# A change to a kernel

A Trainium2 kernel in Tile. Each change is traced through the code before it is run; then its result is given, and at the end why.

## The reference

~~~python
import math
import jax, jax.numpy as jnp
from jax import lax
import numpy as np
D_MODEL = 1024
BATCH = 1
SEQ = 1024
DEPTH = 1
PLE_DIM = 256
NORM_EPS = 1e-6
S5_WIDTH = 512
S5_GROUP = 16
S5_GROUPS = S5_WIDTH // S5_GROUP
S5_STATE = 64
S5_DT_MIN = 1e-3
S5_DT_MAX = 1e-1
LRU_WIDTH = 1280
LRU_HEADS = 10
LRU_HEAD_DIM = LRU_WIDTH // LRU_HEADS
LRU_C = 8.0
CONV_WIDTH = 4
IN_SPLITS = (
    S5_WIDTH,
    2 * S5_WIDTH,
    2 * S5_WIDTH + LRU_WIDTH,
    2 * S5_WIDTH + 2 * LRU_WIDTH,
    2 * S5_WIDTH + 2 * LRU_WIDTH + D_MODEL,
)
IN_COLS = 2 * S5_WIDTH + 2 * LRU_WIDTH + 2 * D_MODEL
kernel_name = 'hybrid_s5_rglru_gated_parallel'
def rms_norm(x, g):
    xf = x.astype(jnp.float32)
    y = xf * lax.rsqrt(jnp.mean(xf * xf, axis=-1, keepdims=True) + NORM_EPS)
    return (y * g.astype(jnp.float32)).astype(x.dtype)
def _linear_combine(e1, e2):
    a1, b1 = e1
    a2, b2 = e2
    return (a1 * a2, a2 * b1 + b2)
def s5_ssm(u, a_re, a_im, log_dt, b_re, b_im, c_re, c_im, d_skip):
    f32 = jnp.float32
    bsz, seqlen, _ = u.shape
    uf = u.astype(f32)
    ug = uf.reshape(bsz, seqlen, S5_GROUPS, S5_GROUP)
    lam = lax.complex(a_re.astype(f32), a_im.astype(f32))
    dt = jnp.exp(log_dt.astype(f32))[:, None]
    a_bar = jnp.exp(lam * dt)
    zoh = (a_bar - 1.0) / lam
    b = lax.complex(b_re.astype(f32), b_im.astype(f32))
    b_bar = zoh[..., None] * b
    bu = lax.complex(jnp.einsum('blgc,gnc->lbgn', ug, jnp.real(b_bar)),
                     jnp.einsum('blgc,gnc->lbgn', ug, jnp.imag(b_bar)))
    a_seq = jnp.broadcast_to(a_bar[None, None], (seqlen, 1, S5_GROUPS, S5_STATE))
    _, states = lax.associative_scan(_linear_combine, (a_seq, bu), axis=0)
    y = (jnp.einsum('lbgn,gcn->blgc', jnp.real(states), c_re.astype(f32))
         - jnp.einsum('lbgn,gcn->blgc', jnp.imag(states), c_im.astype(f32)))
    y = y.reshape(bsz, seqlen, S5_WIDTH) + d_skip.astype(f32) * uf
    return y.astype(u.dtype)
def causal_depthwise_conv(x, w, b):
    y = lax.conv_general_dilated(
        x, w[:, None, :].astype(x.dtype), window_strides=(1,),
        padding=[(CONV_WIDTH - 1, 0)],
        dimension_numbers=('NWC', 'WIO', 'NWC'),
        feature_group_count=x.shape[-1])
    return y + b
def rg_lru(x, w_a, b_a, w_x, b_x, lam):
    f32 = jnp.float32
    bsz, seqlen, _ = x.shape
    xf = x.astype(f32)
    xh = xf.reshape(bsz, seqlen, LRU_HEADS, LRU_HEAD_DIM)
    r = jax.nn.sigmoid(jnp.einsum('blhi,hij->blhj', xh, w_a.astype(f32)).reshape(bsz, seqlen, LRU_WIDTH)
                       + b_a.astype(f32))
    i = jax.nn.sigmoid(jnp.einsum('blhi,hij->blhj', xh, w_x.astype(f32)).reshape(bsz, seqlen, LRU_WIDTH)
                       + b_x.astype(f32))
    log_a = -LRU_C * r * jax.nn.softplus(-lam.astype(f32))
    a = jnp.exp(log_a)
    mult = jnp.sqrt(-jnp.expm1(2.0 * log_a))
    _, h = lax.associative_scan(_linear_combine, (a, mult * (i * xf)), axis=1)
    return h.astype(x.dtype)
def setup_inputs(seed: int = 0) -> dict:
    key = jax.random.key(seed)
    ks = jax.random.split(key, 32)
    f32 = jnp.float32
    def nrm(k, shape, scale):
        return jax.random.normal(k, shape, f32) * scale
    L, D, G, N, C, HD = DEPTH, D_MODEL, S5_GROUPS, S5_STATE, S5_GROUP, LRU_HEAD_DIM
    x = nrm(ks[0], (BATCH, SEQ, D), 1.0)
    p = nrm(ks[1], (DEPTH, BATCH, SEQ, PLE_DIM), 1.0)
    g_pre = 1.0 + nrm(ks[2], (L, D), 0.05)
    w_in = nrm(ks[3], (L, D, IN_COLS), D ** -0.5)
    s5_a_re = -0.5 + nrm(ks[4], (L, G, N), 0.01)
    s5_a_im = math.pi * jnp.arange(N, dtype=f32)[None, None, :] + nrm(ks[5], (L, G, N), 0.01)
    s5_log_dt = jax.random.uniform(ks[6], (L, G), f32, math.log(S5_DT_MIN), math.log(S5_DT_MAX))
    s5_b_re = nrm(ks[7], (L, G, N, C), C ** -0.5)
    s5_b_im = nrm(ks[8], (L, G, N, C), C ** -0.5)
    s5_c_re = nrm(ks[9], (L, G, C, N), N ** -0.5)
    s5_c_im = nrm(ks[10], (L, G, C, N), N ** -0.5)
    s5_d = nrm(ks[11], (L, S5_WIDTH), 1.0)
    w_glu = nrm(ks[12], (L, S5_WIDTH, 2 * S5_WIDTH), S5_WIDTH ** -0.5)
    w_bs = nrm(ks[13], (L, S5_WIDTH, D), S5_WIDTH ** -0.5)
    conv_w = nrm(ks[14], (L, CONV_WIDTH, LRU_WIDTH), CONV_WIDTH ** -0.5)
    conv_b = nrm(ks[15], (L, LRU_WIDTH), 0.01)
    lru_w_a = nrm(ks[16], (L, LRU_HEADS, HD, HD), HD ** -0.5)
    lru_b_a = nrm(ks[17], (L, LRU_WIDTH), 0.01)
    lru_w_x = nrm(ks[18], (L, LRU_HEADS, HD, HD), HD ** -0.5)
    lru_b_x = nrm(ks[19], (L, LRU_WIDTH), 0.01)
    a_c = jax.random.uniform(ks[20], (L, LRU_WIDTH), f32, 0.9, 0.999)
    sig = a_c ** (1.0 / LRU_C)
    lru_lambda = jnp.log(sig) - jnp.log1p(-sig)
    w_bl = nrm(ks[21], (L, LRU_WIDTH, D), LRU_WIDTH ** -0.5)
    w_out = nrm(ks[22], (L, D, D), D ** -0.5)
    g_post = 1.0 + nrm(ks[23], (L, D), 0.05)
    w_ple = nrm(ks[24], (L, PLE_DIM, D), PLE_DIM ** -0.5)
    w_ple_gate = nrm(ks[25], (L, D, D), D ** -0.5)
    return {
        'x': x, 'p': p, 'g_pre': g_pre, 'w_in': w_in,
        's5_a_re': s5_a_re, 's5_a_im': s5_a_im, 's5_log_dt': s5_log_dt,
        's5_b_re': s5_b_re, 's5_b_im': s5_b_im, 's5_c_re': s5_c_re, 's5_c_im': s5_c_im,
        's5_d': s5_d, 'w_glu': w_glu, 'w_bs': w_bs,
        'conv_w': conv_w, 'conv_b': conv_b,
        'lru_w_a': lru_w_a, 'lru_b_a': lru_b_a, 'lru_w_x': lru_w_x, 'lru_b_x': lru_b_x,
        'lru_lambda': lru_lambda, 'w_bl': w_bl, 'w_out': w_out, 'g_post': g_post,
        'w_ple': w_ple, 'w_ple_gate': w_ple_gate,
    }
def reference(x, p, g_pre, w_in, s5_a_re, s5_a_im, s5_log_dt, s5_b_re, s5_b_im,
              s5_c_re, s5_c_im, s5_d, w_glu, w_bs, conv_w, conv_b,
              lru_w_a, lru_b_a, lru_w_x, lru_b_x, lru_lambda, w_bl, w_out, g_post,
              w_ple, w_ple_gate):
    for i in range(DEPTH):
        h = rms_norm(x, g_pre[i])
        proj = h @ w_in[i]
        s5_x, s5_g, lru_x, lru_g, gate_s, gate_l = jnp.split(proj, IN_SPLITS, axis=-1)
        y_s = s5_ssm(s5_x, s5_a_re[i], s5_a_im[i], s5_log_dt[i], s5_b_re[i], s5_b_im[i],
                     s5_c_re[i], s5_c_im[i], s5_d[i])
        glu_a, glu_b = jnp.split(jax.nn.gelu(y_s) @ w_glu[i], 2, axis=-1)
        y_s = glu_a * jax.nn.sigmoid(glu_b) * jax.nn.silu(s5_g)
        z_s = y_s @ w_bs[i]
        c = causal_depthwise_conv(lru_x, conv_w[i], conv_b[i])
        y_l = rg_lru(c, lru_w_a[i], lru_b_a[i], lru_w_x[i], lru_b_x[i], lru_lambda[i])
        z_l = (y_l * jax.nn.silu(lru_g)) @ w_bl[i]
        merged = jax.nn.sigmoid(gate_s) * z_s + jax.nn.sigmoid(gate_l) * z_l
        x = x + rms_norm(merged @ w_out[i], g_post[i])
        x = x + (p[i] @ w_ple[i]) * jax.nn.sigmoid(x @ w_ple_gate[i])
    return x
_drawn_inputs = setup_inputs
def setup_inputs(seed=0):
    import zlib
    import numpy as np
    out = dict(_drawn_inputs(seed))
    spreads = {}
    factors = {'s5_a_re': 200.0,
     'lru_b_a': 40.976,
     'lru_b_x': 25.912,
     's5_a_im': 29.096,
     's5_log_dt': 31.104,
     's5_b_re': 40.144,
     's5_b_im': 40.672,
     's5_c_re': 40.568,
     's5_c_im': 39.968}
    for name, (base, spread) in spreads.items():
        noise = np.random.default_rng([zlib.crc32(name.encode()), seed]).standard_normal(out[name].shape)
        drawn = base * np.exp(spread * noise) if base else spread * noise
        out[name] = __import__('jax').numpy.asarray(drawn.astype(out[name].dtype))
    for name, factor in factors.items():
        out[name] = (out[name] * factor).astype(out[name].dtype)
    return out
~~~

## The kernel

This version passes the check below. Parts that the changes do not touch are left out, as marked.

~~~python
import math
from contextlib import ExitStack
import concourse.bass as bass
import concourse.tile as tile
from concourse import mybir
from concourse._compat import with_exitstack
from concourse.masks import make_identity
F32 = mybir.dt.float32
F32R = mybir.dt.float32r
I32 = mybir.dt.int32
AF = mybir.ActivationFunctionType
ALU = mybir.AluOpType
PSUM = bass.MemoryType.PSUM
DRAM = bass.MemoryType.DRAM
P = 128
NT = 1024
HT = 512
ND = 8
NS = 4
NL = 10
EPS = 1e-6
MAGIC = 12582912.0
# ... lines 23 to 25 left out
TWO_PI = (6.28125, 0.0019340515136718750, 1.2552365660667419e-06, -4.6957524e-10)
CPAR = (("g_pre", 8), ("g_post", 8), ("lam", 10), ("b_a", 10), ("b_x", 10), ("conv_b", 10), ("conv_w", 40))
SPAR = (("a_re", 16), ("a_im", 16), ("log_dt", 16), ("d_skip", 32),
        ("b_re", 256), ("b_im", 256), ("c_re", 256), ("c_im", 256))
PARTS = ("A11", "S2", "A12", "S3", "S1", "A22", "S4")
# ... lines 31 to 33 left out
    def chunk(names):
        first = len(blocks)
        blocks.extend(names)
        return (first, len(names))
    def cut(c):
        for o in range(0, c[1], 4):
            quads.append(("plain", c, o, min(4, c[1] - o)))
    def col(name, m, ks):
        return [(name, k, m) for k in ks]
    def plain(names):
        for o in range(0, len(names), 8):
            cut(chunk(names[o:o + 8]))
    def pairs(name, rows, nk, gates=None, parts=PARTS):
        h = nk // 2
        lo, hi = range(h), range(h, nk)
        c0 = chunk([b for ks in (lo, hi) for r in rows for b in col(name, r[0], ks)])
        c1 = chunk([b for ks in (lo, hi) for r in rows for b in col(name, r[1], ks)])
        for n, part in enumerate(parts):
            quads.append((part, c0, c1, 4))
            if n == 0 and gates is not None:
                plain([("w_a", gates, 0), ("w_x", gates, 0)])
# ... lines 55 to 79 left out
        for _ in range(2):
# ... lines 81 to 83 left out
BLOCKS, QUADS = weight_plan()
class Weights:
    RING = 6
    RAW = 4
    def __init__(self, ctx, tc, src):
        self.nc = tc.nc
        self.src = src
        self.rawp = ctx.enter_context(tc.tile_pool(name="wraw", bufs=self.RAW))
        self.tmp = ctx.enter_context(tc.tile_pool(name="wtmp", bufs=1))
        self.ring = ctx.enter_context(tc.tile_pool(name="wring", bufs=self.RING))
# ... lines 94 to 98 left out
        self.done = []
        self.sums = {}
        self.pos = 0
    def load(self, c):
        if c[1] == 2:
            t = self.tmp.tile([P, 2 * P], F32, tag="rawg", name=f"wraw{self.loads}")
        else:
            t = self.rawp.tile([P, 8 * P], F32, tag="raw", name=f"wraw{self.loads}")
        self.loads += 1
        self.nc.sync.dma_start(t[:, :c[1] * P], self.src[:, c[0] * P:(c[0] + c[1]) * P])
        return t
    def fetch(self, upto):
        while self.fetched <= min(upto, len(QUADS) - 1):
            q = QUADS[self.fetched]
            need = 2 if q[0] == "A11" else 1 if q[0] == "plain" and q[2] == 0 else 0
            small = need == 1 and q[1][1] == 2
            live = self.live[small] = [i for i in self.live[small] if i >= len(self.done)]
            if need + len(live) > (1 if small else self.RAW):
                return
            if need:
                last = self.fetched + (6 if need == 2 else 1 if q[1][1] > 4 else 0)
                last += need == 2 and self.fetched + 1 < len(QUADS) and QUADS[self.fetched + 1][0] == "plain"
                live += [last] * need
                self.raws[self.fetched] = [self.load(c) for c in q[1:1 + need]]
# ... lines 123 to 125 left out
    def sum(self, upto):
        G = self.nc.gpsimd
        while len(self.ready) <= min(upto, len(QUADS) - 1):
            i = len(self.ready)
            self.fetch(i)
            q = QUADS[i]
            s = self.sums
            def add(name, a, b, op, into=None):
                if into is None:
                    s[name] = self.tmp.tile([P, HT], F32, tag=name, name=f"w{name}_{i}")
                else:
                    s[name] = s[into]
                G.tensor_tensor(s[name], s[a], s[b], op)
            if q[0] == "plain":
                _, c, o, n = q
                self.ready.append((self.raws[i][0][:, o * P:(o + n) * P], n))
                continue
            if q[0] == "A11":
                r0, r1 = self.raws[i]
                s.update(A11=r0[:, :HT], A12=r0[:, HT:], A21=r1[:, :HT], A22=r1[:, HT:])
            elif q[0] == "S2":
                add("S1", "A21", "A22", ALU.add)
                add("S2", "S1", "A11", ALU.subtract)
            elif q[0] == "S3":
                add("S3", "A11", "A21", ALU.subtract, "A21")
            elif q[0] == "S4":
                add("S4", "A12", "S2", ALU.subtract, "S2")
            self.ready.append((s[q[0]], 4))
    def make(self, upto):
        nc = self.nc
        while len(self.done) <= min(upto, len(QUADS) - 1):
            i = len(self.done)
            self.sum(i)
            src, n = self.ready[i]
            t = self.ring.tile([P, 2, 4, P], F32R, tag="q", name=f"wq{i}")
            hi = t[:, 0].rearrange("p b m -> p (b m)")[:, :n * P]
            lo = t[:, 1].rearrange("p b m -> p (b m)")[:, :n * P]
            nc.scalar.activation(hi, src, AF.Copy)
            nc.gpsimd.tensor_tensor(lo, src, hi.bitcast(F32), ALU.subtract)
            self.done.append(t)
    def next(self):
        self.make(self.pos)
        t = self.done[self.pos]
        n = QUADS[self.pos][3]
        self.pos += 1
        return [(t[:, 0, b, :], t[:, 1, b, :]) for b in range(n)]
    def ahead(self):
        n = self.pos + self.RING - 2
        self.make(n)
        self.fetch(n + 8)
        self.sum(n + 2)
# ... lines 177 to 186 left out
):
    nc = tc.nc
    V, S, G, T = nc.vector, nc.scalar, nc.gpsimd, nc.tensor
    const = ctx.enter_context(tc.tile_pool(name="const", bufs=1))
    dram = ctx.enter_context(tc.tile_pool(name="dram", bufs=1, space=DRAM))
    pp = ctx.enter_context(tc.tile_pool(name="pp", bufs=6, space=PSUM))
    px = ctx.enter_context(tc.tile_pool(name="px", bufs=2, space=PSUM))
    W = Weights(ctx, tc, w)
    pages = ctx.enter_context(tc.tile_pool(name="pages", bufs=1))
    page_pool = {i: pages for i in range(14)}
    def page(i, name, dt=F32R):
        return page_pool[i].tile([P, 2 * NT], dt, tag=f"pg{i}", name=name)
    ple_d = dram.tile([ND, P, NT], F32, name="ple_d")
    sgl_d = dram.tile([ND, P, NT], F32, name="sgl_d")
    sgs_d = dram.tile([ND, P, NT], F32, name="sgs_d")
    sil_d = dram.tile([NS, P, NT], F32, name="sil_d")
    ms_d = dram.tile([ND, P, NT], F32, name="ms_d")
    yl_d = dram.tile([NL, P, NT], F32, name="yl_d")
    u_d = dram.tile([NS, 8, 16, 8, P], F32, name="u_d")
    y_d = dram.tile([NS, 8, 16, 8, P], F32, name="y_d")
    def cst(shape, name, value=None, dt=F32):
        t = const.tile(shape, dt, name=name)
        if value is not None:
            V.memset(t, value)
        return t
# ... lines 212 to 225 left out
    HALF = [slice(0, HT), slice(HT, NT)]
    def split(hi, lo, src, eng=None):
        S.activation(hi, src, AF.Copy)
        (eng or V).tensor_tensor(lo, src, hi.bitcast(F32), ALU.subtract)
    def three(ps, wb, xb, start, stop, more=False):
        (wh, wl), (xh, xl) = wb, xb
        T.matmul(ps, wh, xh, start=start, stop=False, skip_group_check=more)
        T.matmul(ps, wh, xl, start=False, stop=False, skip_group_check=more)
        T.matmul(ps, wl, xh, start=False, stop=stop, skip_group_check=more)
    def bank(name):
        return pp.tile([P, HT], F32, tag="pp", name=name)
    bg = []
    def tick():
        for g in list(bg):
            if next(g, bg) is bg:
                bg.remove(g)
    def drain():
        while bg:
            tick()
    def plain(nk, rhs, name, halves=(0, 1), wblocks=None):
        ps = {h: bank(f"ps_{name}_{h}") for h in halves}
        k = 0
        while k < nk:
            if wblocks is None:
                W.ahead()
            for wb in (wblocks or W.next()):
                for h in halves:
                    three(ps[h], wb, rhs(k, h), k == 0, k == nk - 1)
                k += 1
            if wblocks is None:
                tick()
        return ps
    def two(nk, rhs, name):
        ps = [[bank(f"ps_{name}{t}_{h}") for h in range(2)] for t in range(2)]
        for k0 in range(0, nk, 4):
            W.ahead()
            wb = W.next()
            if k0 + 4 <= nk:
                W.ahead()
                wb += W.next()
            n = len(wb) // 2
            for k in range(k0, k0 + n):
                for t in range(2):
                    for h in range(2):
                        three(ps[t][h], wb[t * n + k - k0], rhs(k, h), k == 0, k == nk - 1)
                if k % 2:
                    tick()
        return ps
    def strassen(ops, kh, npr, pool, name, dest, done, early_12=False):
        rng = range(npr)
        def run(op, banks, start):
            W.ahead()
            q = W.next()
            for i in rng:
                for k in range(kh):
                    three(banks[i], q[i * kh + k], ops[op](k), start and k == 0, k == kh - 1, not start)
            tick()
        def banks(n):
            return [bank(f"{name}{n}{i}") for i in rng]
        xs = banks("X")
        run("B11", xs, True)
        u2 = pool if isinstance(pool, list) else [
            pool.tile([P, HT], F32, tag=f"u2{i}", name=f"{name}u2{i}", bufs=2 if npr == 1 else 1) for i in rng]
        for i in rng:
            S.activation(u2[i], xs[i], AF.Copy)
        ys = banks("Y")
        run("T2", ys, True)
        for i in rng:
            V.tensor_tensor(u2[i], u2[i], ys[i], ALU.add)
        run("B21", xs, False)
        for i in rng:
            done(i, "11", xs[i])
        mid = [("T3", banks("Z"), "21", "T4"), ("T1", banks("W"), "12", "B22")]
        if early_12:
            mid.reverse()
        c22 = [dest(i, "22") for i in rng]
        for n, (op, bs, _, _) in enumerate(mid):
            run(op, bs, True)
            for i in rng:
                V.tensor_tensor(c22[i], c22[i] if n else u2[i], bs[i], ALU.add)
                if n:
                    done(i, "22", c22[i])
        for n, (_, bs, which, op) in enumerate(mid):
            run(op, bs, False)
            for i in rng:
                c = dest(i, which)
                c = u2[i] if n and c is None else c
                V.tensor_tensor(c, u2[i], bs[i], ALU.add)
                done(i, which, c)
    def build_ops(q, ops, lo_eng):
        q11, q12, q21, q22 = q
        split(*ops["B11"], q11, lo_eng())
        split(*ops["B22"], q22, lo_eng())
        yield
        V.tensor_tensor(q11, q12, q11, ALU.subtract)
        V.tensor_tensor(q12, q22, q12, ALU.subtract)
        V.tensor_tensor(q22, q22, q11, ALU.subtract)
        split(*ops["T2"], q22, lo_eng())
        yield
        split(*ops["B21"], q21, lo_eng())
        V.tensor_tensor(q21, q21, q22, ALU.subtract)
        split(*ops["T3"], q12, lo_eng())
        yield
        split(*ops["T1"], q11, lo_eng())
        split(*ops["T4"], q21, lo_eng())
        yield
    def tok_rstd(pool, ssq, n, name, res, diag=None):
        nch = n // P
        ps = px.tile([P, HT], F32, tag="px", name=f"pst_{name}")
# ... lines 335 to 337 left out
        v = pool.tile([P, 4, ND], F32, tag="rs", name=f"rs_{name}")
# ... lines 339 to 346 left out
        if diag is None:
            diag = pool.tile([P, nch * P], F32, tag="diag", name=f"diag_{name}")
        diag = diag.rearrange("p (c t) -> p c t", c=nch)
        for h in range(n // HT):
            pb = px.tile([P, HT], F32, tag="px", name=f"psb_{name}_{h}")
# ... lines 352 to 355 left out
            for c in range(4):
                cc = 4 * h + c
                T.matmul(pb[:, c * P:(c + 1) * P], ones, diag[:, cc, :], start=True, stop=True)
            res.append(pb)
        yield
    def pexp(take, src, n, name):
        x0, kf, q, e, m1 = (take(n) for _ in range(5))
        si = take(n).bitcast(I32)
        V.tensor_scalar(x0, src, -87.3, 89.0, ALU.max, ALU.min)
        V.tensor_scalar(kf, x0, LOG2E, MAGIC, ALU.mult, ALU.add)
        V.tensor_scalar(kf, kf, MAGIC, None, ALU.subtract)
        V.scalar_tensor_tensor(x0, kf, -LN2_HI, x0, ALU.mult, ALU.add)
        V.scalar_tensor_tensor(x0, kf, -LN2_LO, x0, ALU.mult, ALU.add)
# ... lines 369 to 375 left out
        V.tensor_tensor(m1, q, sc, ALU.mult)
        V.tensor_scalar(q, sc, 0.5, None, ALU.subtract)
        V.tensor_tensor(m1, m1, q, ALU.add)
        V.tensor_scalar(m1, m1, 2.0, None, ALU.mult)
        return e, m1
    def quarter(t):
        return t.rearrange("p (k n) -> p k n", n=HT)
    tc.swap_default_side()
    s5x = ExitStack()
    sk = s5x.enter_context(tc.tile_pool(name="sk", bufs=1))
    pctx = ExitStack()
    pro = pctx.enter_context(tc.tile_pool(name="pro", bufs=1))
    xt = pro.tile([P, ND, NT], F32, name="xt")
    sdp = page(9, "sdp", F32)
    ssq = sdp[:, :NT]
    pf = page(2, "pf", F32).rearrange("p (k n) -> p k n", k=2)
    p_hi = page(3, "p_hi").rearrange("p (k n) -> p k n", k=2)
    p_lo = page(6, "p_lo").rearrange("p (k n) -> p k n", k=2)
    sqs = page(7, "sqs", F32).rearrange("p (k n) -> p k n", k=2)
    nc.sync.dma_start(pf[:, 0, :], p[0:P, :])
    nc.sync.dma_start(pf[:, 1, :], p[P:2 * P, :])
    W.make(0)
    nc.sync.dma_start(cp_t, cpar)
    for k in range(2):
        nc.sync.dma_start(xt[:, k, :], x[k * P:(k + 1) * P, :])
    W.make(2)
    for k in range(2, ND):
        nc.sync.dma_start(xt[:, k, :], x[k * P:(k + 1) * P, :])
    for k in range(2):
        split(p_hi[:, k, :], p_lo[:, k, :], pf[:, k, :])
# ... lines 406 to 412 left out
    cc = sk.tile([P, 3, 256], F32, name="cc")
    bb = sk.tile([P, 2, 256], F32, name="bb")
    dd = sk.tile([16, 32, 16], F32, name="dd")
    r8 = sk.tile([P, 16], F32, name="r8")
    sinp = sk.tile([P, 128], F32, name="sinp")
    cosp = sk.tile([P, 128], F32, name="cosp")
    pw = sk.tile([P, 2, 9, 16], F32, name="pw")
    toep = sk.tile([P, 4, P], F32, name="toep")
    G.memset(toep, 0.0)
    sps = [page(4 + j, f"sp{j}", F32) for j in range(2)]
    spo = [0, 0]
    def take(n):
        j = 0 if spo[0] + n <= 2 * NT else 1
        spo[j] += n
        assert spo[j] <= 2 * NT
        return sps[j][:, spo[j] - n:spo[j]]
    pt = take(sum(n for _, n in SPAR))
    nc.sync.dma_start(pt, spar)
    pv = {}
    o = 0
# ... lines 433 to 435 left out
    def small(n, name):
        return take(n)
    ex_in = small(26, "ex_in")
    V.tensor_copy(ex_in[:, 0:16], pv["log_dt"])
    V.scalar_tensor_tensor(ex_in[:, 16:26], cp["lam"], -1.0, cp["lam"], ALU.mult, ALU.min)
    ex1, _ = pexp(take, ex_in, 26, "a")
    dt = ex1[:, 0:16]
# ... lines 443 to 467 left out
    V.tensor_scalar(kq, ph, 1.0 / (2.0 * math.pi), MAGIC, ALU.mult, ALU.add)
    V.tensor_scalar(kq, kq, MAGIC, None, ALU.subtract)
    for c in TWO_PI:
        V.scalar_tensor_tensor(ph, kq, -c, ph, ALU.mult, ALU.add)
    V.tensor_scalar(ph, ph, 3.1415925, -3.1415925, ALU.min, ALU.max)
    S.activation(sn, ph, AF.Sin, scale=0.5)
    S.activation(cs, ph, AF.Sin, scale=-0.5, bias=halfpi)
# ... lines 475 to 512 left out
    def g16(t):
        return t.rearrange("p (i c) -> p i c", i=16)
# ... lines 515 to 549 left out
    for _ in tok_rstd(pro, ssq, NT, "pre", rb, sdp[:, NT:]):
# ... lines 551 to 556 left out
    def hplain(k, h):
        hi, lo = hq[f"B{1 + k // 4}{1 + h}"]
        return hi[:, k % 4, :], lo[:, k % 4, :]
    for m in range(NS):
        ps = plain(ND, hplain, f"u{m}")
        for h in range(2):
            up = pro.tile([P, 8, 64], F32, tag=f"up{h}", name=f"up{h}_{m}")
# ... lines 564 to 570 left out
    def alt():
        cnt[0] += 1
        return G if cnt[0] % 3 == 0 else V
# ... lines 574 to 588 left out
    ev = s5x.enter_context(tc.tile_pool(name="ev", bufs=2))
    wk = s5x.enter_context(tc.tile_pool(name="wk", bufs=1))
# ... lines 591 to 594 left out
    def s5_table(hb):
        i0 = 2 * hb
        tt = wk.tile([P, 2, 2, P], F32, tag="tt", name=f"tt{hb}", bufs=2)
        s5["tt", hb] = tt
        sa = wk.tile([P, 2, 2, 64], F32, tag="sa", name=f"sa{hb}")
        sb = wk.tile([P, 2, 2, 64], F32, tag="sb", name=f"sb{hb}")
# ... lines 601 to 613 left out
    def powers(t, hb, sl):
        return t[:, sl, 2 * hb:2 * hb + 2].rearrange("p d i -> p i d").unsqueeze(3)
    def s5_out_weights(hb):
        i0 = 2 * hb
        ca_r, ca_i = (wk.tile([P, 2, 9, 16], F32, tag=f"ca_{n}", name=f"ca_{n}{hb}", bufs=2) for n in "ri")
        s5["ca", hb] = (ca_r, ca_i)
        t9 = wk.tile([P, 4, P], F32, tag="kt", name=f"t9_{hb}").rearrange("p g m -> p (g m)")[:, :288]
# ... lines 621 to 629 left out
    def s5_main(hb, table):
        b, i0, g0 = hb // 2, 2 * hb, 4 * (hb % 2)
        ta = wk.tile([P, 2, 2, P], F32, tag="ta", name=f"ta{hb}")
        tb = wk.tile([P, 2, 2, P], F32, tag="tb", name=f"tb{hb}")
        U = wk.tile([P, 4, P], F32, tag="U", name=f"U{hb}")
# ... lines 635 to 648 left out
        dec = wk.tile([P, 2, 2, P], F32, tag="dec", name=f"dec{hb}")
# ... lines 650 to 652 left out
        ps = px.tile([P, HT], F32, tag="px", name=f"pwin{hb}")
# ... lines 654 to 657 left out
        win = wk.tile([P, 2, 2, P], F32, tag="win", name=f"win{hb}")
        S.activation(win.rearrange("p r i n -> p (r i n)"), ps, AF.Copy)
        yield
        kt = wk.tile([P, 4, P], F32, tag="kt", name=f"kt{hb}")[:16]
        for g2 in range(2):
            ps = px.tile([P, HT], F32, tag="px", name=f"pkt{hb}_{g2}")
            rows = slice(64 * g2, 64 * g2 + 64)
            for i in range(2):
                for n, (bt_, ct_) in enumerate(((bb_r, ca_r), (bb_i, ca_i))):
                    T.matmul(ps[:16, i * P:(i + 1) * P], bt_[rows, i0 + i, :],
                             ct_[rows, i, 0:8, :].rearrange("p d c -> p (d c)"), start=n == 0, stop=n == 1)
            S.activation(kt[:, g2::2, :], ps[:16, :2 * P].rearrange("p (g m) -> p g m", g=2), AF.Copy)
        V.tensor_tensor(kt[:, :, 0:16], kt[:, :, 0:16], dd[:, 4 * hb:4 * hb + 4, :], ALU.add)
        for j in range(8):
            nc.sync.dma_start(toep[16 * j:16 * j + 16, :, 16 * j:P], kt[:, :, 0:P - 16 * j])
        yield
        pin = px.tile([P, 2, 2, P], F32, tag="px", name=f"pin{hb}")
# ... lines 675 to 682 left out
        q = wk.tile([P, 2, 2, P], F32, tag="q", name=f"q{hb}")
# ... lines 684 to 687 left out
        V.tensor_tensor(q[:, 0], ta[:, 0], tb[:, 1], ALU.add)
        V.tensor_tensor(q[:, 1], ta[:, 1], tb[:, 0], ALU.subtract)
        if hb < 7:
            s5_out_weights(hb + 1)
# ... lines 692 to 698 left out
        V.memset(q[:, :, :, 0:1], 0.0)
        V.tensor_tensor(q[:, 0, :, 1:], ta[:, 0, :, :e], tb[:, 1, :, :e], ALU.subtract)
        V.tensor_tensor(q[:, 1, :, 1:], ta[:, 1, :, :e], tb[:, 0, :, :e], ALU.add)
        yield
        next(table, None)
        ysb = wk.tile([P, 4, P], F32, tag="kt", name=f"ysb{hb}")
        for g2 in range(2):
            ps = px.tile([P, HT], F32, tag="px", name=f"py{hb}_{g2}")
            rows = slice(64 * g2, 64 * g2 + 64)
            for i in range(2):
                gl = 2 * i + g2
                o_ = ps[:, i * P:(i + 1) * P]
                T.matmul(o_, toep[:, gl, :], U[:, gl, :], start=True, stop=False)
                for r, ct_ in enumerate((ca_r, ca_i)):
                    T.matmul(o_, ct_[rows, i, 1:9, :].rearrange("p d c -> p (d c)"), q[rows, r, i, :],
                             start=False, stop=r == 1)
            S.activation(ysb[:, g2::2, :], ps[:, :2 * P].rearrange("p (g k) -> p g k", g=2), AF.Gelu_apprx_tanh)
        for j in range(8):
            nc.sync.dma_start(y_d[b][g0:g0 + 4, :, j, :].rearrange("g c k -> c g k"), ysb[16 * j:16 * j + 16])
        for _ in table:
            pass
    def s5_all():
        for hb in range(8):
            table = s5_table(hb + 1) if hb < 7 else iter(())
            yield from s5_main(hb, table)
    for _ in s5_table(0):
        pass
    s5_out_weights(0)
    ET = mybir.EngineType
    ctx.enter_context(tc.manual_schedule(engines={ET.PE, ET.DVE, ET.Activation, ET.Pool}))
    def ev_tile(name):
        return ev.tile([P, HT], F32, tag="c", name=name, bufs=4)
    def light(wm, m, dst, silu, pool, tmp):
        def dest(i, which):
            return tmp(f"c{which}_{wm}")
        def done(i, which, c):
            row, h = m + int(which[0]) - 1, int(which[1]) - 1
            t = c
            if which == "11" or silu:
                t = tmp(f"sg{which}_{wm}")
            S.activation(t, c, AF.Sigmoid)
            if silu:
                V.tensor_tensor(t, t, c, ALU.mult)
            nc.sync.dma_start(dst[row][:, HALF[h]], t)
        strassen(hop, 4, 1, pool, f"L{wm}", dest, done)
    bg.append(s5_all())
    for m in range(0, ND, 2):
        light(36 + m, m, sgl_d, False, ev, ev_tile)
    for m in range(0, ND, 2):
        light(28 + m, m, sgs_d, False, ev, ev_tile)
    light(4, 0, sil_d, True, ev, ev_tile)
    drain()
    s5x.close()
    lctx = ExitStack()
    l1 = lctx.enter_context(tc.tile_pool(name="l1", bufs=1))
    def lru_pair(m):
        xp = l1.tile([P, NT + 3], F32, tag="xp", name=f"xp{m}")
        c = l1.tile([P, NT], F32, tag="c", name=f"c{m}", bufs=2)
        g = l1.tile([P, NT], F32, tag="g", name=f"g{m}", bufs=2)
        V.memset(xp[:, 0:3], 0.0)
        w_ = [conv_w[:, 4 * m + j:4 * m + j + 1] for j in range(4)]
        def taps(h, js):
            cs = c[:, HALF[h]]
            for j in js:
                xs = xp[:, h * HT + j:h * HT + j + HT]
                if j == 3:
                    V.tensor_scalar(cs, xs, w_[3], conv_b[:, m:m + 1], ALU.mult, ALU.add)
                else:
                    V.scalar_tensor_tensor(cs, xs, w_[j], cs, ALU.mult, ALU.add)
        def dest(i, which):
            if which == "12":
                return xp[:, 3 + HT:]
            return g[:, HALF[int(which[1]) - 1]]
        def done(i, which, v):
            if which == "11":
                S.activation(xp[:, 3:3 + HT], v, AF.Copy)
                bg.append(lru_rest(m, taps, c, g))
            elif which == "12":
                taps(1, (3, 0, 1, 2))
        strassen(hop, 4, 1, l1, f"R{m}", dest, done, True)
    def lru_rest(m, taps, c, g):
        taps(0, (3, 0))
# ... lines 781 to 783 left out
        chl = [l1.tile([P, 2, HT], F32R, tag=f"chl{h}", name=f"chl{m}{h}") for h in range(2)]
        split(chl[0][:, 0], chl[0][:, 1], c[:, HALF[0]])
        yield
        yield
        r = l1.tile([P, NT], F32, tag="r", name=f"r{m}")
        i = l1.tile([P, NT], F32, tag="i", name=f"i{m}")
        wb = W.next()
        def gates(h):
            for t, b, bias in ((r, wb[0], b_a), (i, wb[1], b_x)):
                ps = px.tile([P, HT], F32, tag="px", name=f"pg{m}{h}")
                three(ps, b, (chl[h][:, 0], chl[h][:, 1]), True, True)
                S.activation(t[:, HALF[h]], ps, AF.Sigmoid, bias=bias[:, m:m + 1])
        gates(0)
        split(chl[1][:, 0], chl[1][:, 1], c[:, HALF[1]])
        yield
        ta = l1.tile([P, NT], F32, tag="ta", name=f"lta{m}")
        sq = l1.tile([P, NT], F32, tag="sq", name=f"sq{m}")
# ... lines 801 to 803 left out
        S.activation(ta, r, AF.Tanh, scale=sp8[:, m:m + 1])
# ... lines 805 to 807 left out
        S.activation(r, r, AF.Exp, scale=nsp8[:, m:m + 1])
# ... lines 809 to 814 left out
        V.tensor_tensor_scan(sq, r, i, 0.0, ALU.mult, ALU.add)
        for _ in range(3 if m < NL - 1 else 1):
            yield
        V.tensor_tensor(g, sq, g, ALU.mult)
        nc.sync.dma_start(yl_d[m], g)
    for m in range(NL):
        lru_pair(m)
    def op_pages(names, idx):
        t = {n: page(i, f"{names}{n}").rearrange("p (s k n) -> p s k n", s=2, k=2)
             for n, i in zip(("B11", "T2", "B21", "T3", "T1", "T4", "B22"), idx)}
        return t, {n: (lambda k, v=v: (v[:, 0, k, :], v[:, 1, k, :])) for n, v in t.items()}
    gops = {}
    gel = []
    def gel_load():
        for i in range(2):
            gel.append(page(i, f"gel{i}", F32).rearrange("p (k j c) -> p k j c", k=2, j=8))
        for b in range(NS):
            nc.sync.dma_start(gel[b // 2][:, b % 2], y_d[b].rearrange("g c j k -> (g c) j k"))
    yl = [None] * NL
    def yl_page(m):
        t = page(2 + m, f"yl{m}", F32).rearrange("p (s n) -> p s n", s=2)
        nc.sync.dma_start(t[:, 1], yl_d[m])
        yl[m] = t.bitcast(F32R)
        return t
    def yl_split(m, t):
        S.activation(yl[m][:, 0], t[:, 1], AF.Copy)
        (G if m % 3 == 2 else V).tensor_tensor(yl[m][:, 1], t[:, 1], t[:, 0], ALU.subtract)
    def yl_make():
        ts = []
        for pages_, splits in ((0, 0), (2, 0), (4, 0), (6, 1), (8, 2), (9, 3), (10, 4), (10, 6), (10, 8), (10, 10)):
            while len(ts) < pages_:
                ts.append(yl_page(len(ts)))
            if splits == 4:
                gel_load()
            while yl_done[0] < splits:
                yl_split(yl_done[0], ts[yl_done[0]])
                yl_done[0] += 1
            yield
    yl_done = [0]
    ylg = yl_make()
    bg.append(ylg)
    spare = []
    for tag, nb in (("xp", 1), ("c", 2)):
        t = l1.tile([P, NT + 3 if tag == "xp" else NT], F32, tag=tag, name=f"spare_{tag}", bufs=nb)
        spare += [t[:, HALF[0]], t[:, HALF[1]]]
    def spare_tile(name):
        spare.append(spare.pop(0))
        return spare[-1]
    light(6, 2, sil_d, True, l1, spare_tile)
    for gen in [g for g in bg if g is not ylg]:
        for _ in gen:
            pass
        bg.remove(gen)
    lctx.close()
    rp = ctx.enter_context(tc.tile_pool(name="rp", bufs=1))
    page_pool.update({i: rp for i in (14, 15, 16, 17, 18)})
    hctx = ExitStack()
    h2 = hctx.enter_context(tc.tile_pool(name="h2", bufs=1))
    def gel_build():
        gt, gop = op_pages("ge", range(12, 19))
        gops.update(gop)
        gq = [gel[a // 2][:, :, :, 64 * (a % 2):64 * (a % 2) + 64].rearrange("p k j c -> p k c j")
              for a in range(4)]
        yield from build_ops(
            gq, {n: [v[:, s].rearrange("p k (c j) -> p k c j", j=8) for s in range(2)] for n, v in gt.items()},
            lambda: V)
    def ylr(k, h):
        return yl[k][:, 0, HALF[h]], yl[k][:, 1, HALF[h]]
    def bl(ds):
        gs = {}
        for d in ds:
            for h in range(2):
                gs[d, h] = h2.tile([P, HT], F32, tag=f"g{d % 2}{h}", name=f"blg{d}{h}")
                nc.sync.dma_start(gs[d, h], sgl_d[d][:, HALF[h]])
        ps = two(NL, ylr, "bl") if len(ds) > 1 else [plain(NL, ylr, f"bl{ds[0]}")]
        for t, d in enumerate(ds):
            for h in range(2):
                V.tensor_tensor(gs[d, h], gs[d, h], ps[t][h], ALU.mult)
                nc.sync.dma_start(ms_d[d][:, HALF[h]], gs[d, h])
    bg.append(gel_build())
    bl((0, 1))
    drain()
    ysf = [page(i, f"ysf{i}", F32).rearrange("p (k n) -> p k n", k=2) for i in range(2)]
    for js, kk in (((0, 2), 0), ((1, 3), 1)):
        for i in range(2):
            nc.sync.dma_start(ysf[i][:, kk, :], sil_d[js[i]])
    et = quarter(page(11, "et", F32))
    ec = [h2.tile([P, HT], F32, tag=f"g0{i}", name=f"ec{i}") for i in range(2)]
    def glu(kk):
        def dest(i, which):
            return {"12": None, "22": ec[i], "21": et[:, 2 + i, :]}[which]
        def done(i, which, v):
            y = ysf[i][:, kk, HALF[int(which[1]) - 1]]
            if which[0] == "1":
                t = et[:, 2 + i, :]
                S.activation(t, v, AF.Sigmoid)
                V.tensor_tensor(y, y, t, ALU.mult)
            if which == "21":
                V.tensor_tensor(y, y, v, ALU.mult)
            elif which == "12":
                V.tensor_tensor(y, y, ec[i], ALU.mult)
        strassen(gops, 2, 2, [et[:, i, :] for i in range(2)], f"E{kk}", dest, done)
    glu(0)
    glu(1)
    yt, yop = op_pages("ys", range(12, 19))
    def ys_build():
        t = yl_page(NL - 1)
        yield
        yl_split(NL - 1, t)
        for kk in range(2):
            yield from build_ops([ysf[a // 2][:, kk, HALF[a % 2]] for a in range(4)],
                                 {n: [v[:, s, kk, :] for s in range(2)] for n, v in yt.items()}, lambda: V)
    bg.append(ys_build())
    for d in range(2, ND):
        bl((d,))
    drain()
    hctx.close()
    mpg = ((3, 4, 5, 6), (7, 8, 9, 10))
    def quads8(idx, name):
        t = [[quarter(page(idx[2 * s + q], f"{name}{s}{q}")) for q in range(2)] for s in range(2)]
        return lambda s, k: t[s][k // 4][:, k % 4, :]
    mt = [quads8(mpg[h], f"mg{h}") for h in range(2)]
    fctx = ExitStack()
    f1 = fctx.enter_context(tc.tile_pool(name="f1", bufs=1))
    gsp = quarter(page(0, "gsp", F32))
    mlp = quarter(page(1, "mlp", F32))
    ftp = quarter(page(2, "ftp", F32))
    slot = [0]
    late = []
    def flush(n):
        while len(late) > n:
            V.tensor_tensor(*late.pop(0), ALU.subtract)
    for d in range(0, ND, 4):
        def dest(i, which, d=d):
            return None if which == "12" else ftp[:, 2 * int(which[1]) - 2 + i, :]
        def done(i, which, v, d=d):
            row, h = d + 2 * i + int(which[0]) - 1, int(which[1]) - 1
            n = slot[0] = slot[0] + 1
            g, ml = gsp[:, n % 4, :], mlp[:, n % 4, :]
            nc.sync.dma_start(g, sgs_d[row][:, HALF[h]])
            nc.sync.dma_start(ml, ms_d[row][:, HALF[h]])
            V.tensor_tensor(g, g, v, ALU.mult)
            (G if n % 4 == 1 else V).tensor_tensor(g, g, ml, ALU.add)
            S.activation(mt[h](0, row), g, AF.Copy)
            late.append((mt[h](1, row), g, mt[h](0, row).bitcast(F32)))
            flush(1)
        strassen(yop, 2, 2, f1, f"F{d}", dest, done)
    flush(0)
    fctx.close()
    x1p = [page(i, f"x1{i}", F32).rearrange("p (k n) -> p k n", k=2) for i in (11, 12, 13, 14)]
    for k in range(ND):
        nc.sync.dma_start(x1p[k // 2][:, k % 2], x[k * P:(k + 1) * P, :])
    def x1(k, h):
        return x1p[k // 2][:, k % 2, HALF[h]]
    po = ctx.enter_context(tc.tile_pool(name="po", bufs=1))
    plp, sbp, sqp = (quarter(page(i, n, F32)) for i, n in ((0, "plp"), (1, "sbp"), (2, "sqp")))
    def out_half(h):
        mix = [quarter(page(15 + 2 * h + q, f"mix{h}{q}", F32)) for q in range(2)]
        ssq = sqp[:, h, :]
        bs = {}
        for n in range(2 * ND):
            q, m = n // 4 % 2, n // 8 * 4 + n % 4
            if not q:
                bs[m] = bank(f"ps_o{h}{m}")
            W.ahead()
            for b, wb in enumerate(W.next()):
                k = 4 * q + b
                three(bs[m], wb, (mt[h](0, k), mt[h](1, k)), k == 0, k == ND - 1)
            tick()
            if not q:
                continue
            ps = bs[m]
            S.activation(mix[m // 4][:, m % 4, :], ps, AF.Copy)
            if m == 0:
                S.activation(ssq, ps, AF.Square)
            else:
                sq = sqp[:, 2 + m % 2, :]
                S.activation(sq, ps, AF.Square)
# ... lines 993 to 995 left out
    def post_half(h, mix, ssq):
        out_ = []
        yield from tok_rstd(po, ssq, HT, f"post{h}", out_)
        rb = out_[0]
        x1hl[h] = hl = quads8(mpg[h], f"x1hl{h}")
        for k in range(ND):
            mk = mix[k // 4][:, k % 4, :]
            V.tensor_tensor(mk, mk, rb, ALU.mult)
            V.scalar_tensor_tensor(x1(k, h), mk, gpost[:, k:k + 1], x1(k, h), ALU.mult, ALU.add)
            split(hl(0, k), hl(1, k), x1(k, h))
            yield
    def gate_half(h, hl):
        for m in range(ND):
            pl = plp[:, m % 4, :]
            nc.sync.dma_start(pl, ple_d[m][:, HALF[h]])
            ps = plain(ND, lambda k, _: (hl(0, k), hl(1, k)), f"pg{h}{m}", (h,))[h]
            sb = sbp[:, m % 4, :]
            S.activation(sb, ps, AF.Sigmoid)
            V.tensor_tensor(sb, sb, pl, ALU.mult)
            V.tensor_tensor(sb, sb, x1(m, h), ALU.add)
            nc.sync.dma_start(out[m * P:(m + 1) * P, HALF[h]], sb)
    bg.append(post_half(0, *out_half(0)))
    m1 = out_half(1)
    drain()
    bg.append(post_half(1, *m1))
    gate_half(0, x1hl[0])
    drain()
    gate_half(1, x1hl[1])
def kernel(**inputs):
# ... lines 1025 to 1028 left out
    def cols(v):
        return v.reshape(-1, P).T
    blocks = []
    for nm, k, m in BLOCKS:
        if nm in ("w_a", "w_x"):
            blocks.append(a["lru_" + nm][0, k])
        else:
            blocks.append(a[nm][0, k * P:(k + 1) * P, m * P:(m + 1) * P])
    def states(v):
        return v.reshape(16, P).T
    def chans(v):
        return v.reshape(16, P, 16).transpose(1, 0, 2).reshape(P, 256)
    v = {
# ... lines 1042 to 1051 left out
        "d_skip": np.tile(a["s5_d"][0].reshape(32, 16).T, (8, 1)),
# ... lines 1053 to 1064 left out
    arrays = {n: np.ascontiguousarray(t) for n, t in arrays.items()}
    nc = bacc.Bacc("TRN2", target_bir_lowering=False, num_devices=1)
    aps = [
        nc.dram_tensor(n, t.shape, mybir.dt.from_np(t.dtype), kind="ExternalInput").ap()
        for n, t in arrays.items()
    ]
    aps.append(nc.dram_tensor("out_t", (NT, NT), F32, kind="ExternalOutput").ap())
# ... lines 1072 to 1076 left out
~~~

## The check

Each version is built for the chip and then run in the instruction-level simulator with its race detector on. The run must end, and the outputs must be finite and agree with the reference within bounds. A version can fail by a data race, a semaphore race, a deadlock, NaN or inf, wrong values, a read of memory that it has not written, or a refusal by the build. The simulator fills memory that was never written with NaN and refuses most reads of bytes that still belong to an earlier tile. Tile gives a tile its slot at its first write; tiles of one tag take their slots in the order in which the code first writes them, while other ready work may be reordered; a deadlock over slots is found when the kernel is built.

## Change 1, to the kernel above

~~~diff
--- before.py
+++ after.py
@@ -268,10 +268,9 @@
                 for t in range(2):
                     for h in range(2):
                         three(ps[t][h], wb[t * n + k - k0], rhs(k, h), k == 0, k == nk - 1)
-                if k % 2:
-                    tick()
+                tick()
         return ps
-    def strassen(ops, kh, npr, pool, name, dest, done, early_12=False):
+    def strassen(ops, kh, npr, pool, name, dest, done, early_12=False, post=lambda: None):
         rng = range(npr)
         def run(op, banks, start):
             W.ahead()
@@ -288,13 +287,16 @@
             pool.tile([P, HT], F32, tag=f"u2{i}", name=f"{name}u2{i}", bufs=2 if npr == 1 else 1) for i in rng]
         for i in rng:
             S.activation(u2[i], xs[i], AF.Copy)
+        post()
         ys = banks("Y")
         run("T2", ys, True)
         for i in rng:
             V.tensor_tensor(u2[i], u2[i], ys[i], ALU.add)
+        post()
         run("B21", xs, False)
         for i in rng:
             done(i, "11", xs[i])
+        post()
         mid = [("T3", banks("Z"), "21", "T4"), ("T1", banks("W"), "12", "B22")]
         if early_12:
             mid.reverse()
@@ -305,6 +307,7 @@
                 V.tensor_tensor(c22[i], c22[i] if n else u2[i], bs[i], ALU.add)
                 if n:
                     done(i, "22", c22[i])
+            post()
         for n, (_, bs, which, op) in enumerate(mid):
             run(op, bs, False)
             for i in rng:
@@ -312,6 +315,7 @@
                 c = u2[i] if n and c is None else c
                 V.tensor_tensor(c, u2[i], bs[i], ALU.add)
                 done(i, which, c)
+            post()
     def build_ops(q, ops, lo_eng):
         q11, q12, q21, q22 = q
         split(*ops["B11"], q11, lo_eng())
@@ -837,14 +841,17 @@
         yl[m] = t.bitcast(F32R)
         return t
     def yl_split(m, t):
-        S.activation(yl[m][:, 0], t[:, 1], AF.Copy)
+        if m % 2:
+            S.activation(yl[m][:, 0], t[:, 1], AF.Copy)
+        else:
+            V.tensor_copy(yl[m][:, 0], t[:, 1])
         (G if m % 3 == 2 else V).tensor_tensor(yl[m][:, 1], t[:, 1], t[:, 0], ALU.subtract)
     def yl_make():
         ts = []
-        for pages_, splits in ((0, 0), (2, 0), (4, 0), (6, 1), (8, 2), (9, 3), (10, 4), (10, 6), (10, 8), (10, 10)):
+        for pages_, splits in ((0, 0), (2, 0), (4, 0), (6, 0), (8, 1), (9, 2), (10, 3), (10, 5), (10, 7), (10, 9), (10, 10)):
             while len(ts) < pages_:
                 ts.append(yl_page(len(ts)))
-            if splits == 4:
+            if splits == 3:
                 gel_load()
             while yl_done[0] < splits:
                 yl_split(yl_done[0], ts[yl_done[0]])
@@ -871,6 +878,8 @@
     hctx = ExitStack()
     h2 = hctx.enter_context(tc.tile_pool(name="h2", bufs=1))
     def gel_build():
+        while ylg in bg:
+            yield
         gt, gop = op_pages("ge", range(12, 19))
         gops.update(gop)
         gq = [gel[a // 2][:, :, :, 64 * (a % 2):64 * (a % 2) + 64].rearrange("p k j c -> p k c j")
@@ -940,10 +949,17 @@
     mlp = quarter(page(1, "mlp", F32))
     ftp = quarter(page(2, "ftp", F32))
     slot = [0]
-    late = []
-    def flush(n):
-        while len(late) > n:
-            V.tensor_tensor(*late.pop(0), ALU.subtract)
+    todo, late = [], []
+    def merge(n):
+        for _ in range(min(n, len(todo))):
+            g, v, ml, row, h = todo.pop(0)
+            if v is not None:
+                V.tensor_tensor(g, g, v, ALU.mult)
+            (G if row % 4 == 1 else V).tensor_tensor(g, g, ml, ALU.add)
+            S.activation(mt[h](0, row), g, AF.Copy)
+            late.append((mt[h](1, row), g, mt[h](0, row).bitcast(F32)))
+            if len(late) > 1:
+                V.tensor_tensor(*late.pop(0), ALU.subtract)
     for d in range(0, ND, 4):
         def dest(i, which, d=d):
             return None if which == "12" else ftp[:, 2 * int(which[1]) - 2 + i, :]
@@ -953,13 +969,15 @@
             g, ml = gsp[:, n % 4, :], mlp[:, n % 4, :]
             nc.sync.dma_start(g, sgs_d[row][:, HALF[h]])
             nc.sync.dma_start(ml, ms_d[row][:, HALF[h]])
-            V.tensor_tensor(g, g, v, ALU.mult)
-            (G if n % 4 == 1 else V).tensor_tensor(g, g, ml, ALU.add)
-            S.activation(mt[h](0, row), g, AF.Copy)
-            late.append((mt[h](1, row), g, mt[h](0, row).bitcast(F32)))
-            flush(1)
-        strassen(yop, 2, 2, f1, f"F{d}", dest, done)
-    flush(0)
+            if which == "11":
+                V.tensor_tensor(g, g, v, ALU.mult)
+                v = None
+            todo.append((g, v, ml, row, h))
+        u2 = [f1.tile([P, HT], F32, tag=f"u{i}{d}", name=f"Fu{i}{d}") for i in range(2)]
+        strassen(yop, 2, 2, u2, f"F{d}", dest, done, post=lambda: merge(1 + len(todo) // 4))
+    merge(len(todo))
+    while late:
+        V.tensor_tensor(*late.pop(0), ALU.subtract)
     fctx.close()
     x1p = [page(i, f"x1{i}", F32).rearrange("p (k n) -> p k n", k=2) for i in (11, 12, 13, 14)]
     for k in range(ND):
~~~

### Trace

1. The diff, hunk by hunk.
 - `two`: `tick()` now runs after every k, not only odd k.
 - `strassen`: new parameter `post`, a no-op by default, called after the u2 copy, after the T2 add, after the "11" dones, after each of the two `mid` adds, and after each of the last two runs.
 - `yl_split`: even m makes the F32R high part with `V.tensor_copy`; odd m stays on `S.activation`.
 - `yl_make`: eleven entries instead of ten; `gel_load` at `splits == 3`.
 - `gel_build`: yields while `ylg in bg`.
 - Merge stage F: `done` queues (g, v, ml, row, h) in `todo`; `merge(n)` does the arithmetic later; `late` still holds one deferred subtraction. u2 becomes four f1 tiles, tags `u00`, `u10`, `u04`, `u14`. Pages 0 (`gsp`), 1 (`mlp`), 2 (`ftp`) and 3 to 10 (`mt`) are involved.

2. `two` and `yl_make`. Is each yl page split before its matmul is traced? `light(6, 2, ...)` makes seven ticks, one per `run`. Entries 1 to 7 are consumed, the seventh being `(10, 3)`, so yl 0, 1 and 2 are split. In `bl((0, 1))`, k=0 uses yl0, then the tick gives 5; k=1 uses yl1, tick gives 7; k=2, tick gives 9; k=3 uses yl3, tick gives 10. At every k more pages are split than are read. At k=9 all ten were made long before. The second operand `ylr(k, h)` reads both parts, and both are written in `yl_split`. The seventh entry still brings pages to 10 at the same tick as before, so the load of `yl_d[9]` keeps its place, and `gel_load` also stays in the seventh entry.

3. `gel_build`. Can it wait for ever on `while ylg in bg`? The tick after k=4 resumes `ylg` past its last entry, so `bg.remove(g)` runs. `list(bg)` has `gel_build` after it in the same tick, which then leaves the loop. Five ticks remain in `two`, and `drain()` finishes whatever is left. `gops` is filled before `glu(0)`. It ends.

4. `V.tensor_copy(yl[m][:, 0], t[:, 1])`: both in SBUF, F32 to F32R. VectorE already writes F32R in the printed subtraction on the next line, and writes such tiles in `split`. The subtraction reads `t[:, 0]`, the F32 view of the same tile, so the dependency is visible. Source and destination are disjoint halves of the page. A same-engine read after write gets its semaphore from the framework. No fault in the operands is visible; the Trainium skill does not say how VectorE rounds into float32r, but the remainder is computed from the stored value.

5. u2 in stage F. `isinstance(pool, list)` holds, so `u2 = pool`. Space: four tiles of 2 KiB, 8 KiB per partition. The `h2` pool just closed held tags `g00`, `g01`, `g10`, `g11`, also 8 KiB, on top of the same pools. It fits. The "12" entries hold v = u2[i] of d=0 into the d=4 call, where tags `u04` and `u14` are other memory; those values survive.

6. `v` for the others. "11" multiplies at once from the PSUM bank and sets `v = None`, so no bank is held. "22" uses ftp 2 and 3, "21" uses ftp 0 and 1. Their next writers are the d=4 adds after T3 and T4. From the counts in step 7 the d=0 entries are all merged before those. No overwrite of v.

7. The four slots of `gsp` and `mlp`: can the DMA of done number n overwrite slot n % 4 while an earlier entry still needs it? Run d=0 by hand, with `todo` and `late` written as done numbers.
 - post after X, post after T2: `todo` is empty, nothing.
 - "11": n=1, 2. post: merge(1+2//4)=1, merges 1. todo [2], late [1].
 - T3 post: merge 1, merges 2; late [1,2] pops 1. late [2].
 - T1, "22": n=3 (slot 3), n=4 (slot 0). post: merge 1, merges 3; pops 2. todo [4], late [3].
 - T4, "21": n=5 (slot 1), n=6 (slot 2). todo [4,5,6]; merge(1+3//4)=1, merges 4; pops 3. todo [5,6], late [4].
 - B22, "12": n=7 (slot 3; entry 3 is finished), then n=8 (slot 0).
 At n=8 the previous holder of slot 0 is entry 4. Its `ml` has been consumed, so `mlp` is safe. Its g has not: `late` still holds `(mt[h](1, row), g, mt[h](0, row).bitcast(F32))` with g = `gsp[:, 0, :]`.

8. Does something flush `late` before that DMA? `V.tensor_tensor(*late.pop(0), ALU.subtract)` stands only inside `merge` and in the final `while late`. No `post` runs between the two `done` calls of "12", nor between the "21" post and them. So the code writes `nc.sync.dma_start(g, sgs_d[row][:, HALF[h]])` for n=8 first. The following post is merge(1+4//4)=2; merging 5 pops entry 4, whose subtraction then reads slot 0.

9. What does the framework do with that? It tracks accesses in traced order: the DMA waits for the earlier readers and the writer of slot 0 (mult, add, activation of entry 4), and the late subtraction waits for the DMA. All is ordered, so there is no race; the subtraction deterministically reads the newly loaded gate of n=8. The bytes are written, and the page tile is the same one, so no foreign or unwritten read occurs.

10. Effect. Entry 4 is "22", i=1, d=0: row = 0+2+1 = 3, h = 1. Its high part is correct, but the low part becomes sgs(n=8) minus high, so high plus low is roughly the sigmoid gate of row 2 (n=8 is "12", i=1: row 0+2+0 = 2, h=1) instead of the merged value. Before the change `flush(1)` ran in each done, so entry 4 was subtracted at n=5.

11. The d=4 call. todo [7,8], late [6] at its start. Its first two posts merge 7 and 8, late [8]. n=9 and 10 take slots 1 and 2, whose entries 5 and 6 are finished. The pattern then repeats: at n=16 late holds entry 12, with row 4+2+1 = 7, h = 1. That block is spoiled too. The end `merge(len(todo))` and `while late` finish the rest correctly.

12. Size of the error. `out_half(1)` uses `mt[1](1, k)` for k=3 and k=7 in `three`, as the moving operand of `wh`. Two of eight contraction blocks over all second-half tokens carry a different finite quantity, a gate within 0 to 1 in place of a merged sum. The mix, its normalisation and then x1 and the gate for tokens 512 to 1023 change at order one in those contributions, far above rounding. Values stay finite.

13. Weighing. Build, slots and banks show no new obstruction: `gel_build` ends, u2 fits, and every page is written before its reads. The only fault found is the overwritten `gsp` slot 0 at n=8 and again at n=16, certain on every schedule since it lies in the program order. The forecast is that the run should end cleanly and the comparison with the reference should fail.

Verdict before the run: it gives wrong values (chance of passing: 3 in 100).

### Result

The version gave wrong values.

~~~text
output 0 (1, 1024, 1024): relative error 4.610e-01 (under 2e-2 is asked for); farthest at (0, 546, 75): 3.5499842166900635 for -1.4911448955535889
~~~

## Trying a fix

Steps 7 to 11 found it: `done` for n=8 and n=16 reloads `gsp` slot 0 while `late` still holds entry 4 or 12. Error 4.610e-01, farthest at token 546, fits their h=1. Each load needs n-4 subtracted first, so at most three entries may stay in `todo` plus `late`.

~~~diff
--- before.py
+++ after.py
@@ -967,4 +967,6 @@
             row, h = d + 2 * i + int(which[0]) - 1, int(which[1]) - 1
             n = slot[0] = slot[0] + 1
+            while late and len(todo) + len(late) > 3:
+                V.tensor_tensor(*late.pop(0), ALU.subtract)
             g, ml = gsp[:, n % 4, :], mlp[:, n % 4, :]
             nc.sync.dma_start(g, sgs_d[row][:, HALF[h]])
~~~

At n=8 `todo` is [5, 6, 7] and `late` is [4], so entry 4 is subtracted before the load; n=16 likewise retires 12. Elsewhere at most three entries wait, so nothing else moves. The next post merges 5 and 6, leaving [7, 8] and late [6] as before. No memory or bank is added, and the subtraction needs only values already traced. A second wrong value hidden under the large error is the remaining risk. Chance of passing: 93 in 100.

The patched version passed the check.

The run confirms that retiring entry 4 before n=8 and entry 12 before n=16 cures the wrong values; on a chip the patched version was not run. It adds only the order that four `gsp` slots demand and keeps every part of the change. It gives up the deferral of those two subtractions past their loads, and the load of n=8 or n=16 now waits for the subtraction of entry 4 or 12, as it did before change 1. The other hunks passed together and were not tested alone.

## Why change 1 failed

The rule comes from the code: a buffer whose slots rotate inside one tile, as `gsp` here, may be reloaded only after its last deferred reader has been traced, and Tile keeps the order in which conflicting accesses are traced, even a wrong one. Before the change, `flush(1)` in each `done` retired the previous entry, so four slots were ample. A chip would compute the same kind of wrong values, since the program order itself is wrong; this was not run.

The trace in hindsight. The forecast was right. Steps 7 and 8 decided it: at n=8 slot 0 still belonged to entry 4 in `late`, with no `post` between the two "12" calls. Recounted, `merge` takes 1, 1, 1, 1 and then 2 entries from "11" onward in the first call, and n=16 meets entry 12. Step 10's rows 3 and 2 hold, as do the seven ticks and the split counts 5, 7, 9, 10 of step 2. The patched version keeps the `yl_make`, `gel_build`, `yl_split` and u2 changes, which settles the doubts of steps 2 to 5 for the simulator only.

To carry over. When a change moves work from each producer call into a later batched flush, run the counts by hand up to the last deferred reader of each rotating buffer, the second queue included, and compare them with the number of slots at every reload.
